# A change to a kernel

A Trainium2 kernel in Tile for eight cores. Each change is traced through the code before it is run; then its result is given, and at the end why.

## The inputs

From the reference program:

~~~python
D_MODEL = 1024
BATCH = 1
SEQ = 512
DEPTH = 2
POOL_WIDTH = 256
POOL_GROUPS = 4
POOL_GROUP_DIM = POOL_WIDTH // POOL_GROUPS
POOL_WINDOWS = (2, 4, 8, 16)
ATTN_HEADS = 4
ATTN_QK_DIM = 64
ATTN_V_DIM = 2 * ATTN_QK_DIM
ATTN_QK_WIDTH = ATTN_HEADS * 2 * ATTN_QK_DIM
ATTN_WIDTH = ATTN_HEADS * ATTN_V_DIM
Q_BLOCK = 128
LRU_WIDTH = 256
LRU_BLOCKS = 4
LRU_BLOCK_DIM = LRU_WIDTH // LRU_BLOCKS
LRU_CONV_WIDTH = 4
LRU_C = 8.0
LRU_DIRECTIONS = 2
N_BRANCH = 3
D_FF = 2816
NORM_EPS = 1e-6
SUBLN_EPS = 1e-5
IN_SPLITS = (POOL_WIDTH, ATTN_QK_WIDTH, ATTN_QK_WIDTH, ATTN_WIDTH, LRU_WIDTH, LRU_WIDTH, N_BRANCH * D_MODEL)
IN_WIDTH = 256 + 512 + 512 + 512 + 256 + 256 + 3 * 1024
kernel_name = "hybrid_pool_diffattn_rglru_encoder"
_first_inputs = setup_float32
_narrow_inputs = setup_float32
~~~

The reference program's inputs, by name, type and shape, before any split over the cores:

~~~text
x: bfloat16 [1, 512, 1024]
ffn1_norm: bfloat16 [2, 1024]
ffn1_w_in: bfloat16 [2, 1024, 5632]
ffn1_w_out: bfloat16 [2, 2816, 1024]
mix_norm: bfloat16 [2, 1024]
w_in: bfloat16 [2, 1024, 5376]
pool_w: bfloat16 [2, 4, 64, 64]
pool_scale: bfloat16 [2, 256]
attn_lambda: bfloat16 [2, 4, 64]
attn_subln: bfloat16 [2, 128]
lru_conv_w: bfloat16 [2, 4, 256]
lru_conv_b: bfloat16 [2, 256]
lru_w_a: bfloat16 [2, 2, 4, 64, 64]
lru_b_a: bfloat16 [2, 2, 256]
lru_w_x: bfloat16 [2, 2, 4, 64, 64]
lru_b_x: bfloat16 [2, 2, 256]
lru_lambda: bfloat16 [2, 2, 256]
w_branch_pool: bfloat16 [2, 256, 1024]
w_branch_attn: bfloat16 [2, 512, 1024]
w_branch_lru: bfloat16 [2, 256, 1024]
merge_bias: bfloat16 [2, 3, 1024]
w_out: bfloat16 [2, 1024, 1024]
ffn2_norm: bfloat16 [2, 1024]
ffn2_w_in: bfloat16 [2, 1024, 5632]
ffn2_w_out: bfloat16 [2, 2816, 1024]
final_norm: bfloat16 [1024]
~~~

## The kernel

This version passes the check below. Parts that the changes do not touch are left out, as marked.

~~~python
import math
import numpy as np
import concourse.bass as bass
from concourse import mybir
AF = mybir.ActivationFunctionType
OP = mybir.AluOpType
AX = mybir.AxisListType
BF = mybir.dt.bfloat16
F32 = mybir.dt.float32
I32 = mybir.dt.int32
GROUPS = [list(range(8))]
ALL8 = ("core_a", "core_b", "hbm")
PAIR4 = ("core_a", "core_b")
D, S, F, L = 1024, 512, 2816, 2
# ... lines 15 to 33 left out
def _consts():
    q = np.arange(S)
    dist = np.abs(q[:, None] - q[None, :]).astype(np.float32)
    bias = np.zeros((8, 128, 2, S), np.float32)
# ... lines 38 to 40 left out
        bias[c] = rows.reshape(2, 128, S).transpose(1, 0, 2)
    band = np.zeros((4, 128, 4, S), np.float32)
# ... lines 43 to 48 left out
        band[g] = m.reshape(4, 128, S).transpose(1, 0, 2)
# ... lines 50 to 62 left out
def kernel(tc, ins, outs):
# ... lines 64 to 87 left out
    ):
        def pst(shape=(128, 512), dt=F32, name="ps"):
            return pp.tile(list(shape), dt, name=name, tag="ps")
        def dma(o, i, eng=None):
            return (eng or nc.sync).dma_start(out=o, in_=i)
        def gated(anchor, fns):
            for k, fn in enumerate(fns):
                r = fn()
                if k == 0 and anchor is not None:
                    tc.add_manual_dep(
                        r.ins, anchor.ins.name,
                        mybir.DependencyInfo(mybir.DependencyClass.Sync, mybir.DependencyReason.DATA),
                        reason="paced load")
        W = {}
        def ffn_loads(key, l):
            wi = fp.tile([128, 8, 2, FC], BF, name=f"wi_{key}{l}", tag="wi")
            wo = fp.tile([128, 3, D], BF, name=f"wo_{key}{l}", tag="wo")
            W[key, l] = (wi, wo)
            src = ins[f"{key}_w_in"][l].rearrange("(t p) f -> p t f", p=128)
            ws = ins[f"{key}_w_out"][l]
            fns = []
            for u in range(2):
                for c in range(2):
                    fns.append(lambda c=c, u=u: dma(wi[:, 4 * c:4 * c + 4, u, :],
                                                    src[:, 4 * c:4 * c + 4, bass.ds(pid * FC + F * u, FC)]))
            fns.append(lambda: dma(wo[:, 0:2, :], ws[0:256, :].rearrange("(t p) d -> p t d", p=128)))
            fns.append(lambda: dma(wo[:96, 2, :], ws[256:352, :]))
            return fns
        def mix_loads(l):
# ... lines 117 to 122 left out
            ba = wp.tile([128, 4, 128], BF, name=f"ba{l}")
            bl = wp.tile([128, 8, 128], BF, name=f"bl{l}")
            wom = wp.tile([128, D], BF, name=f"wom{l}")
# ... lines 126 to 134 left out
            gate = [lambda b=b: dma(wg[:, :, b, :], w[:, :, bass.ds(pid * 128 + 2304 + 1024 * b, 128)])
# ... lines 136 to 143 left out
        for h in range(2):
            dma(xrow[32 * h:32 * h + 32, :], ins["x"][0, bass.ds(pid * 32 + 256 * h, 32), :])
        ident = wp.tile([128, 128], BF, name="ident")
        dma(ident[:], ident_d[:, :], nc.scalar)
        gr = wp.tile([16, 128], BF, name="gr")
        gr2 = wp.tile([40, 128], BF, name="gr2")
        dma(gr[0:16], ins["ffn1_norm"].rearrange("l (t p) -> (l t) p", p=128), nc.scalar)
        ones = wp.tile([128, 128], BF, name="ones")
        nc.vector.memset(ones[:], 1.0 / D)
        pr = wp.tile([32, 128], BF, name="pr")
# ... lines 154 to 172 stand in the diff
        bpr = wp.tile([64, 2, 4, 128], BF, name="bpr")
        for l in range(L):
            dma(pw[:, l], ins["pool_w"][l].rearrange("g c d -> c g d"))
            dma(bpr[:, l], ins["w_branch_pool"][l].rearrange("(g c) d -> c g d", g=4))
        dma(gr2[0:16], ins["mix_norm"].rearrange("l (t p) -> (l t) p", p=128))
        dma(gr2[16:32], ins["ffn2_norm"].rearrange("l (t p) -> (l t) p", p=128))
        dma(gr2[32:40], ins["final_norm"].rearrange("(t p) -> t p", p=128))
        dma(sel[:], sel_d[bass.ds(par, 1)].rearrange("o c d -> (o c) d"))
        fold = wp.tile([64, 32], BF, name="fold")
        dma(fold[:], fold_d[:, :])
# ... lines 183 to 185 left out
        bias = wp.tile([128, 2, S], mybir.dt.float16, name="bias")
        band = wp.tile([128, 4, S], BF, name="band")
# ... lines 188 to 191 left out
        def newton_rsqrt(v, n, tag, iters=2):
            y = ap.tile([128, n], F32, name=f"ny{tag}", tag=f"ny{tag}")
            t = ap.tile([128, n], F32, name=f"nt{tag}", tag=f"nt{tag}")
            nc.vector.tensor_scalar(y[:].bitcast(I32), v.bitcast(I32), -0.5, float(0x5F3759DF),
                                    op0=OP.mult, op1=OP.add)
            yield
            for _ in range(iters):
                nc.vector.tensor_tensor(t[:], y[:], y[:], op=OP.mult)
                yield
                nc.vector.scalar_tensor_tensor(t[:], t[:], -0.5, v, op0=OP.mult, op1=OP.mult)
                yield
                nc.vector.scalar_tensor_tensor(y[:], t[:], 1.5, y[:], op0=OP.add, op1=OP.mult)
                yield
            return y
# ... lines 206 to 208 left out
        last = {}
# ... lines 210 to 212 left out
        def sum_sq(sq):
            ss = sp.tile([128, 64], F32, name="ss", tag="ss")
# ... lines 215 to 218 left out
        def gtiles(h):
            return ([bp.tile([128, 8, 128], BF, name=f"ag{h}{k}", tag=f"ag{h}{k}") for k in range(2)],
                    bp.tile([128, 8, 32], F32, name=f"rs{h}", tag=f"rs{h}"))
        def outs_of(gt):
            return [gt[0][0][:], gt[0][1][:], gt[1][:]]
        def send_x(cc, s, gt, k, xg):
            inc = cc.remote_dma_broadcast_einops(gt[0][k][:], xg[:].rearrange("p t i -> p (t i)"),
                                                 remote_sem=cc.sems[s + k], repeat="R p f -> S p R f")
            cc.wait_inc(cc.sems[s + k], inc, acquire=[gt[0][k][:]])
        def send_r(cc, s, gt, y):
            inc = cc.remote_dma_broadcast_einops(gt[1][:], y, remote_sem=cc.sems[s + 2],
                                                 repeat="R p f -> S p R f")
            cc.wait_inc(cc.sems[s + 2], inc, acquire=[gt[1][:]])
# ... lines 232 to 237 left out
        def exchange(dst, src, stream, **kw):
            with tc.collective(replica_groups=GROUPS, shared_outs=[dst], sems=1, stream=stream) as cc:
                (recv,) = cc.sems
                inc = cc.remote_dma_broadcast_einops(dst, src, remote_sem=recv, **kw)
                cc.wait_inc(recv, inc, acquire=[dst])
        def rtiles(h):
            return [bp.tile([128, 8, 128], BF, name=f"rv{h}{k}", tag=f"rv{h}{k}") for k in range(2)]
        def block(outs_, stream):
            return tc.collective(replica_groups=GROUPS, shared_outs=outs_, sems=len(outs_), stream=stream)
        def send_p(cc, s, r, sa, k):
            inc = cc.remote_dma_broadcast_einops(r[k][:], sa[k][:].rearrange("p s t i -> p s (t i)"),
                                                 remote_sem=cc.sems[s + k], rearrange="R p S f -> S p R f")
            cc.wait_inc(cc.sems[s + k], inc, acquire=[r[k][:]])
        def srcs(h):
            return [bp.tile([128, 8, 4, 32], BF, name=f"sr{h}{k}", tag=f"sr{h}{k}") for k in range(2)]
        def evac(sa, ps, dp, scale):
            o = sa[dp // 2][:, :, 2 * (dp % 2):2 * (dp % 2) + 2, :].rearrange("p s j i -> p j s i")
            i = ps[:].rearrange("p (j s i) -> p j s i", j=2, i=32)
            if dp % 2 == 0:
                r = nc.scalar.activation(o, i, AF.Copy, scale=scale)
# ... lines 258 to 264 stand in the diff
                gt = gtiles(h)
                ctx = block(outs_of(gt), f"s{h}")
                cc = ctx.__enter__()
            xn = ap.tile([128, 8, 32], F32, name=f"x{h}", tag=f"x{h}")
            res["x"] = xn
# ... lines 270 to 288 stand in the diff
                    xg = bp.tile([128, 4, 32], BF, name=f"xg{h}{k}", tag=f"xg{h}{k}")
# ... lines 290 to 302 stand in the diff
                res["xn"] = xo
            else:
                send_r(cc, s, gt, y[:])
                res["g"] = G(gt)
# ... lines 307 to 312 stand in the diff
                    return
        def weave(p, q):
            live = [p, q]
            while live:
                for z in list(live):
                    try:
                        next(z)
                    except StopIteration:
                        live.remove(z)
        def ffn(h, g, key, l, res):
            wi, wo = W[key, l]
            hT = ap.tile([128, 3, 256], BF, name=f"hT{h}", tag=f"hT{h}")
            def mm(ps, u, o, n):
                for t in range(8):
                    last["mm"] = nc.tensor.matmul(ps[:n, :256], lhsT=wi[:, t, u, o:o + n], rhs=g[t],
                                                  start=(t == 0), stop=(t == 7))
            def act(ft, n, pg, pu):
                gt = ap.tile([128, 256], F32, name="gt", tag="gt")
# ... lines 331 to 350 left out
            next(a1)
            p2 = pst(), pst()
            mm(p2[0], 0, 256, 96)
            yield
            run(a1)
            mm(p2[1], 1, 256, 96)
            yield
            run(act(2, 96, *p2))
# ... lines 359 to 368 stand in the diff
                for dp in range(4):
                    for j in range(2):
                        dt = 2 * dp + j
                        nc.tensor.matmul(po[dp][:, 256 * j:256 * j + 256],
                                         lhsT=wo[:96, 2, 128 * dt:128 * dt + 128], rhs=hT[:96, 2],
                                         start=False, stop=True, skip_group_check=True)
                    evac(sa, po[dp], dp, 0.5)
                    if dp % 2:
                        send_p(cc, 0, r, sa, dp // 2)
            res["r"] = r
# ... lines 379 to 381 left out
        def prep():
            pt = pst((128, 32), BF, "pt")
            nc.tensor.transpose(pt[:], pr[:], ident[:32, :32])
            pv = wp.tile([128, 32], F32, name="pv")
# ... lines 386 to 390 left out
            nc.vector.tensor_scalar(t[0][:], lam, -1.0, None, op0=OP.mult)
            lpr = mp.tile([128, 4, 64], F32, name="lpr")
            sm = mp.tile([128, 4], F32, name="lsm")
            for k in range(4):
                nc.vector.tensor_tensor(lpr[:, k], al[:, k // 2, 2 * (k % 2)], al[:, k // 2, 2 * (k % 2) + 1],
                                        op=OP.mult)
            nc.vector.tensor_tensor(t[1][:], t[0][:], lam, op=OP.min)
            nc.vector.tensor_reduce(sm[:], lpr[:], axis=AX.X, op=OP.add)
            nc.scalar.activation(t[2][:], t[1][:], AF.Exp)
            ex = mp.tile([128, 4], F32, name="lex")
# ... lines 401 to 406 stand in the diff
                for g in range(4):
                    nc.tensor.transpose(pt2[:, g], pw[:, l, g], ident[:64, :64])
                pq = mp.tile([64, 8, 96], BF, name=f"pwT{l}")
                nc.gpsimd.memset(pq[:, :, 32:64], 0.0)
                v = pt2[:].rearrange("p g (c i) -> p (g c) i", c=2)
                nc.vector.tensor_copy(pq[:, :, 0:32], v)
                nc.vector.tensor_copy(pq[:, :, 64:96], v)
                pwT.append(pq)
            pc = pst()
            nc.tensor.matmul(pc[:, 0:2], lhsT=sel[:], rhs=pvb[0:64, :], start=True, stop=True)
            dg = wp.tile([64, 8, 128], BF, name="dg")
            bps = [mp.tile([64, 4, 128], BF, name=f"bps{l}") for l in range(L)]
            for l in range(L):
                for j in range(4 * l, 4 * l + 4):
# ... lines 421 to 430 stand in the diff
            for l in range(L):
                nc.vector.tensor_scalar(sub[:, l:l + 1], pv[:, l:l + 1], 1.0 - LAM0[l], None, op0=OP.mult)
            nlam = wp.tile([128, 2], F32, name="nlam")
            for l in range(L):
                nc.vector.tensor_tensor(nlam[:, l:l + 1], ex[:, 2 * l + 1:2 * l + 2], ex[:, 2 * l:2 * l + 1],
                                        op=OP.subtract)
            for l in range(L):
                nc.vector.tensor_scalar(nlam[:, l:l + 1], nlam[:, l:l + 1], -LAM0[l], None, op0=OP.add)
            nc.vector.tensor_scalar(t[5][:], t[3][:], -1.0, None, op0=OP.add)
# ... lines 440 to 448 left out
            sc = wp.tile([64, 2, 2], F32, name="spc")
# ... lines 450 to 455 left out
            for l in range(L):
# ... lines 457 to 464 left out
                P[l] = dict(nlam=nlam[:, l:l + 1], sp=[sc[:, i, l:l + 1] for i in range(2)],
# ... lines 466 to 469 left out
            yield
        def mixer(l, g0, x, r1, res, pace):
            w, p = W["mix", l], P[l]
            g = [g0, None]
            LX = mp.tile([64, 515], BF, name="LX")
# ... lines 475 to 480 stand in the diff
            PT = mp.tile([32, S], BF, name="PT")
            VP = mp.tile([128, 4, 160], BF, name="VP")
            TG = mp.tile([128, 3, S], F32, name="TG")
            XF = mp.tile([128, S], BF, name="XF")
            tr = mp.tile([64, S], F32, name="tr")
            ti = mp.tile([64, S], F32, name="ti")
            aa = mp.tile([64, S], F32, name="aa")
            th = mp.tile([64, S], F32, name="lth")
            hs = mp.tile([64, S], BF, name="hs")
            BL = mp.tile([128, 256], BF, name="BL")
            def add1_mul(eng, o, i0, i1):
                if eng is nc.vector:
                    eng.scalar_tensor_tensor(o, i0, 1.0, i1, op0=OP.add, op1=OP.mult)
                else:
                    eng.tensor_scalar(o, i0, 1.0, None, op0=OP.add)
                    eng.tensor_tensor(o, o, i1, op=OP.mult)
            def proj(h, wt):
                ps = pst()
                for t in range(8):
                    last["mm"] = nc.tensor.matmul(ps[:, :256], lhsT=w[wt][:, t, :], rhs=g[h][t],
                                                  start=(t == 0), stop=(t == 7))
                return ps
            def mulr(h, o, ps, a=0, b=128, sc=None):
                if sc is None:
                    nc.vector.tensor_tensor(o, ps[a:b, :256], g[h].rs[a:b], op=OP.mult)
# ... lines 506 to 512 stand in the diff
            def vt_evac(h, ps):
                vt = ap.tile([128, 256], BF, name="vt", tag="vt")
                mulr(h, vt[:], ps)
                return vt
            def vp_build(h, vt):
                pv = pst((128, 2, 160), BF, "pvt")
                for st in range(2):
                    nc.tensor.transpose(pv[:, st, 0:128], vt[:, 128 * st:128 * st + 128], ident[:])
                    nc.tensor.transpose(pv[:, st, 128:160], PT[:, 256 * h + 128 * st:256 * h + 128 * st + 128],
                                        ident[:32, :32])
                nc.vector.tensor_copy(VP[:, 2 * h:2 * h + 2], pv[:])
            def gate(h, b, ps=None, o=0):
                ps = ps or pst()
                for t in range(8):
                    nc.tensor.matmul(ps[:, o:o + 256], lhsT=w["wg"][:, t, b, :], rhs=g[h][t],
                                     start=(t == 0), stop=(t == 7))
                return ps
            def gate_mul(h, b, ps, o=0):
                nc.vector.tensor_tensor(TG[:, b, 256 * h:256 * h + 256], ps[:, o:o + 256], g[h].rs, op=OP.mult)
            def gate_act(h, b):
# ... lines 533 to 546 stand in the diff
                ps = pst()
                for j in range(4):
                    nc.tensor.matmul(ps[:, :c1 - c0], lhsT=p["dg"][:, j], rhs=LX[:, c0 + j:c1 + j],
                                     start=(j == 0), stop=(j == 3))
                nc.scalar.activation(XF[:, c0:c1], ps[:, :c1 - c0], AF.Identity, bias=p["cb"])
            def lru_gate(k):
                c0, c1 = COL[k]
                ps = pst()
# ... lines 555 to 561 left out
            def lru_i(k, eng):
                c0, c1 = COL[k]
                add1_mul(eng, ti[:, c0:c1], ti[:, c0:c1], XF[0:64, c0:c1])
            def lru_y(k, eng):
                c0, c1 = COL[k]
                eng.tensor_tensor(tr[:, c0:c1], aa[:, c0:c1], aa[:, c0:c1], op=OP.mult)
                add1_mul(eng, tr[:, c0:c1], tr[:, c0:c1], th[:, c0:c1])
            def lru_sq(k):
                c0, c1 = COL[k]
                nc.scalar.activation(th[:, c0:c1], tr[:, c0:c1], AF.Sqrt, scale=0.25)
            def lru_u(k, eng):
                c0, c1 = COL[k]
                eng.tensor_tensor(ti[:, c0:c1], ti[:, c0:c1], th[:, c0:c1], op=OP.mult)
            def scan_f(k):
                c0, c1 = COL[k]
                nc.vector.tensor_tensor_scan(hs[0:32, c0:c1], aa[0:32, c0:c1], ti[0:32, c0:c1],
                                             0.0 if k == 0 else hs[0:32, c0 - 1:c0], op0=OP.mult, op1=OP.add)
            pres = {}
            po1 = post(1, r1, x[1], ("mx", l), pres)
            pl = proj(0, "wl")
# ... lines 582 to 617 stand in the diff
            QT = mp.tile([128, 256], BF, name="QT")
            nc.vector.tensor_copy(QT[:], QF[:, bass.ds(vpar, 256)])
            conv(1)
            Ex, dgs, pss = {}, {}, {}
            def score(qt):
                for m in range(2):
                    ps = pst()
                    nc.tensor.matmul(ps[:], lhsT=QT[64 * m:64 * m + 64, 128 * qt:128 * qt + 128],
                                     rhs=KT[64 * m:64 * m + 64, :], start=True, stop=True)
                    pss[qt, m] = ps
            score(0)
            lru_gate(1)
# ... lines 630 to 641 stand in the diff
                Ex[qt, m] = e, su
            def diag(qt, m):
                e, su = Ex[qt, m]
                rc = mp.tile([128, 1], F32, name=f"rc{qt}{m}")
                nc.vector.reciprocal(rc[:], su[:])
                if m == 1:
                    nc.vector.tensor_tensor(rc[:], rc[:], p["nlam"], op=OP.mult)
                d = mp.tile([128, 128], BF, name=f"dgm{qt}{m}")
                nc.vector.tensor_scalar(d[:], ident[:], rc[:], None, op0=OP.mult)
# ... lines 651 to 677 stand in the diff
                    for m in range(2):
                        nc.tensor.matmul(ps[:, 128 * kt:128 * kt + 128],
                                         lhsT=Ex[qt, m][0][:, 128 * kt:128 * kt + 128], rhs=dgs[qt, m][:],
                                         start=(m == 0), stop=(m == 1))
                wt = ap.tile([128, S], BF, name="wt", tag="wt")
# ... lines 683 to 686 left out
            pa = None
            drs = []
            def att_v(qt, wt):
                po = pst()
                for kt in range(4):
                    nc.tensor.matmul(po[:, :128], lhsT=wt[:, 128 * kt:128 * kt + 128], rhs=VP[:, kt, 0:128],
                                     start=(kt == 0), stop=(kt == 3))
                jk = ap.tile([128, 128], BF, name="jk", tag="jk")
                nc.scalar.activation(jk[:], po[:, :128], AF.Square, accum_out=vs[:, qt:qt + 1])
                nc.scalar.activation(vs[:, qt:qt + 1], vs[:, qt:qt + 1], AF.Sqrt, bias=epst[:], scale=1.0 / 128)
                return po
            def att_n(qt, po):
                nc.vector.tensor_copy(oa[:, qt], po[:, :128])
                y = ap.tile([128, 1], F32, name="ry", tag="ry")
                nc.vector.reciprocal(y[:], vs[:, qt:qt + 1])
# ... lines 702 to 737 stand in the diff
            bctx.__exit__(None, None, None)
            pace(2)
# ... lines 740 to 755 stand in the diff
                    nc.tensor.matmul(ys[h][0][:, :256], lhsT=p["wpl"][a:a + 32, R], rhs=bla[a:a + 32, R, :],
# ... lines 757 to 792 stand in the diff
            for _ in f:
                pass
        x, g = [None, None], [None, None]
        gts = [gtiles(h) for h in range(2)]
        with block([o for gt in gts for o in outs_of(gt)], "b") as cc:
            pgt = pst((128, 16), BF, "pgt")
            nc.tensor.transpose(pgt[:], gr[0:16], ident[:16, :16])
            nc.vector.tensor_copy(gains[:, 0:16], pgt[:])
            pxt = pst((128, 8, 64), BF, "pxt")
            for t in range(8):
                nc.tensor.transpose(pxt[:, t, :], xrow[:, 128 * t:128 * t + 128], ident[:64, :64])
            sq = bp.tile([128, 8, 64], BF, name="sqi")
            nc.scalar.activation(sq[:], pxt[:], AF.Square)
            for h in range(2):
                for k in range(2):
                    a, b = 4 * k, 4 * k + 4
                    xg = bp.tile([128, 4, 32], BF, name=f"xg{h}{k}", tag=f"xg{h}{k}")
                    last["xg"] = nc.vector.tensor_tensor(xg[:], pxt[:, a:b, 32 * h:32 * h + 32],
                                                         gain_bc(("f1", 0), a, b), op=OP.mult)
# ... lines 812 to 817 stand in the diff
            try:
                while True:
                    next(ng)
            except StopIteration as e:
                y = e.value
            for h in range(2):
                send_r(cc, 3 * h, gts[h], y[:, 32 * h:32 * h + 32])
# ... lines 825 to 827 left out
        def unit(h, g, key, l, pend=None, hooks=()):
            res = {}
# ... lines 830 to 847 left out
            if pend:
                until(pend, "R")
            run(f)
            return res["r"]
        mix = {0: mix_loads(0)}
        pp_ = prep()
        next(pp_)
        for l in range(L):
            last_l = l + 1 == L
# ... lines 857 to 863 stand in the diff
                x[1], g[1] = pres["x"], pres["g"]
                gated(last["evac"], mix[1][1])
            q0 = {}
            r1 = unit(1, g[1], "ffn1", l, post(0, r0, x[0], ("mx", l), q0))
            x[0], g[0] = q0["x"], q0["g"]
            def pace(k, l=l):
                if k == 0:
                    if l == 0:
                        gated(last["mm"], mix[0][1][2:] + const_loads[:1])
                    else:
# ... lines 874 to 882 stand in the diff
            q0, q1 = {}, {}
            gts = [gtiles(h) for h in range(2)]
            with block([o for gt in gts for o in outs_of(gt)], "b") as cc:
                a, b = (post(h, mres["r"][h], x[h], ("f2", l), q, cc, 3 * h, gts[h])
# ... lines 887 to 893 stand in the diff
                loads = ffn_loads("ffn1", 1)
                gated(last["xg"], loads[:3])
                mix[1] = mix_loads(1)
            r0 = unit(0, g[0], "ffn2", l)
            if not last_l:
                gated(last["evac"], loads[3:])
            q0, q1 = {}, {}
            nk = ("fin", 0) if last_l else ("f1", l + 1)
            r1 = unit(1, g[1], "ffn2", l, post(0, r0, x[0], nk, q0))
            x[0], g[0] = q0["x"], q0.get("g")
# ... lines 904 to 910 stand in the diff
                for t in range(2):
                    nc.tensor.transpose(po[32 * q:32 * q + 32, t, :], xn[:, 2 * q + t, :], ident[:],
                                        tile_position=(0, 32 * q))
            ob = mp.tile([128, 256], BF, name=f"ob{h}")
            nc.vector.tensor_copy(ob[:], po[:].rearrange("p t i -> p (t i)"))
            og = mp.tile([128, 8, 256], BF, name=f"og{h}", tag=("bla", "ata")[h])
            exchange(og[:], ob[:], f"s{h}", repeat="R p f -> S p R f")
# ... lines 918 to 924 left out
~~~

## The check

Each version is built for the chip and then run in the instruction-level simulator with its race detector on. The run must end, and the outputs must be finite and agree with the reference within bounds. A version can fail by a data race, a semaphore race, a deadlock, NaN or inf, wrong values, a read of memory that it has not written, or a refusal by the build. The simulator fills memory that was never written with NaN and refuses most reads of bytes that still belong to an earlier tile. Tile gives a tile its slot at its first write; tiles of one tag take their slots in the order in which the code first writes them, while other ready work may be reordered; a deadlock over slots is found when the kernel is built.

## Change 1, to the kernel above

~~~diff
--- before.py
+++ after.py
@@ -154,19 +154,21 @@
         nc.vector.memset(pr[:], 0.0)
         epst = wp.tile([128, 1], F32, name="epst")
         nc.vector.memset(epst[:], 1e-5)
+        epsn = wp.tile([128, 1], F32, name="epsn")
+        nc.vector.memset(epsn[:], 1e-6)
+        dmy = wp.tile([128, 1], F32, name="dmy")
         dma(pr[14:16, 0:64], ins["lru_lambda"].rearrange("l a b -> l (a b)"), nc.scalar)
         al = wp.tile([128, 2, 4, 64], BF, name="al")
         dma(al[:], ins["attn_lambda"][:, :, :].unsqueeze(0).to_broadcast([128, 2, 4, 64]), nc.scalar)
         dma(pr[0:2], ins["attn_subln"][:, :], nc.scalar)
         dma(pr[2:10, 0:64], ins["lru_conv_w"].rearrange("l j c -> (l j) c"), nc.scalar)
         dma(pr[10:12, 0:64], ins["lru_conv_b"][:, :], nc.scalar)
+        dma(pr[12:14, 0:64], ins["lru_b_a"].rearrange("l a b -> l (a b)"), nc.scalar)
+        dma(pr[12:14, 64:128], ins["lru_b_x"].rearrange("l a b -> l (a b)"), nc.scalar)
         fw = ffn_loads("ffn1", 0)
-        gated(None, fw[:2])
-        dma(pr[12:14, 0:64], ins["lru_b_a"].rearrange("l a b -> l (a b)"))
-        dma(pr[12:14, 64:128], ins["lru_b_x"].rearrange("l a b -> l (a b)"))
+        gated(None, fw[:4])
         dma(pr[16:24, 0:64], ins["pool_scale"].rearrange("l (g c) -> (l g) c", g=4))
         dma(pr[24:30], ins["merge_bias"].rearrange("l b d -> (l b) d"))
-        gated(None, fw[2:4])
         sel = wp.tile([64, 128], BF, name="sel")
         pw = wp.tile([64, 2, 4, 64], BF, name="pw")
         lw = wp.tile([128, 2, 4, 32], BF, name="lw")
@@ -258,7 +260,7 @@
             else:
                 r = nc.vector.tensor_scalar(o, i, scale, None, op0=OP.mult)
             last["evac"] = r
-        def post(h, r, x, gkey, res, cc=None, s=0, gt=None):
+        def post(h, r, x, gkey, res, cc=None, s=0, gt=None, quick=False):
             fin = gkey[0] == "fin"
             ctx = None
             if not fin and cc is None:
@@ -270,19 +272,19 @@
             sq = bp.tile([128, 8, 32], BF, name=f"sq{h}", tag=f"sq{h}")
             if fin:
                 xf32 = bp.tile([128, 8, 32], F32, name=f"xf{h}", tag=f"xf{h}")
-            for k in range(2):
+            s1 = [bp.tile([128, 4, 128], BF, name=f"s1{h}{k}", tag=f"s1{h}{k}") for k in range(2)]
+            s2 = [bp.tile([128, 2, 128], BF, name=f"s2{h}{k}", tag=f"s2{h}{k}") for k in range(2)]
+            xa = [bp.tile([128, 128], F32, name=f"xa{h}{k}", tag=f"xa{h}{k}") for k in range(2)]
+            def piece(k):
                 a, b = 4 * k, 4 * k + 4
-                s1 = bp.tile([128, 4, 128], BF, name=f"s1{h}", tag=f"s1{h}")
-                nc.vector.tensor_tensor(s1[:], r[k][:, 0:4], r[k][:, 4:8], op=OP.add)
-                yield None
-                s2 = bp.tile([128, 2, 128], BF, name=f"s2{h}", tag=f"s2{h}")
-                nc.vector.tensor_tensor(s2[:], s1[:, 0:2], s1[:, 2:4], op=OP.add)
-                yield None
-                xa = bp.tile([128, 128], F32, name=f"xa{h}", tag=f"xa{h}")
-                nc.vector.tensor_tensor(xa[:], s2[:, 0], x[:, a:b].rearrange("p t i -> p (t i)"), op=OP.add)
-                yield None
-                nc.vector.tensor_tensor(xn[:, a:b].rearrange("p t i -> p (t i)"), s2[:, 1], xa[:], op=OP.add)
-                yield None
+                nc.vector.tensor_tensor(s1[k][:], r[k][:, 0:4], r[k][:, 4:8], op=OP.add)
+                yield
+                nc.vector.tensor_tensor(s2[k][:], s1[k][:, 0:2], s1[k][:, 2:4], op=OP.add)
+                yield
+                nc.vector.tensor_tensor(xa[k][:], s2[k][:, 0], x[:, a:b].rearrange("p t i -> p (t i)"), op=OP.add)
+                yield
+                nc.vector.tensor_tensor(xn[:, a:b].rearrange("p t i -> p (t i)"), s2[k][:, 1], xa[k][:], op=OP.add)
+                yield
                 if fin:
                     nc.vector.tensor_tensor(xf32[:, a:b], xn[:, a:b], gain_bc(gkey, a, b), op=OP.mult)
                 else:
@@ -290,13 +292,33 @@
                     last["xg"] = nc.vector.tensor_tensor(xg[:], xn[:, a:b], gain_bc(gkey, a, b), op=OP.mult)
                     send_x(cc, s, gt, k, xg)
                 nc.scalar.activation(sq[:, a:b], xn[:, a:b], AF.Square)
-                yield "AB"[k]
+                yield
+            pa, pb = piece(0), piece(1)
+            next(pa)
+            yield None
+            next(pa)
+            yield None
+            for _ in range(3):
+                next(pb)
+                yield None
+                next(pa)
+                yield "A" if _ == 0 else None
+            next(pb)
+            yield None
+            next(pb)
+            yield "B"
             ss = sum_sq(sq)
             yield "S"
-            v = ap.tile([128, 32], F32, name=f"v{h}", tag=f"v{h}")
-            nc.vector.tensor_scalar(v[:], ss[:, 0:32], 1e-6, None, op0=OP.add)
-            yield None
-            y = yield from newton_rsqrt(v[:], 32, f"n{h}")
+            if quick:
+                y = ap.tile([128, 32], F32, name=f"v{h}", tag=f"v{h}")
+                nc.scalar.activation(y[:], ss[:, 0:32], AF.Sqrt, bias=epsn[:])
+                yield None
+                nc.vector.reciprocal(y[:], y[:])
+            else:
+                v = ap.tile([128, 32], F32, name=f"v{h}", tag=f"v{h}")
+                nc.vector.tensor_scalar(v[:], ss[:, 0:32], 1e-6, None, op0=OP.add)
+                yield None
+                y = yield from newton_rsqrt(v[:], 32, f"n{h}")
             if fin:
                 xo = bp.tile([128, 8, 32], BF, name=f"xo{h}", tag=f"xo{h}")
                 nc.vector.tensor_tensor(xo[:], xf32[:], y[:].unsqueeze(1).broadcast_to([128, 8, 32]), op=OP.mult)
@@ -307,6 +329,16 @@
             if ctx:
                 ctx.__exit__(None, None, None)
             yield "R"
+        def steps(*fns):
+            for f in fns:
+                f()
+                yield
+        def table(fn):
+            nc.scalar.activation(dmy[:], epst[:], fn)
+        def warm(n):
+            ps = pst()
+            for _ in range(n):
+                nc.tensor.matmul(ps[:, :128], lhsT=ones[:], rhs=ones[:], start=True, stop=True)
         def until(gen, label):
             for v in gen:
                 if v == label:
@@ -359,10 +391,10 @@
             r, sa = rtiles(h), srcs(h)
             with block([t[:] for t in r], f"s{h}") as cc:
                 po = [pst() for _ in range(4)]
-                for dp in range(4):
-                    for j in range(2):
-                        dt = 2 * dp + j
-                        for ft in range(2):
+                for ft in range(2):
+                    for dp in range(4):
+                        for j in range(2):
+                            dt = 2 * dp + j
                             nc.tensor.matmul(po[dp][:, 256 * j:256 * j + 256],
                                              lhsT=wo[:, ft, 128 * dt:128 * dt + 128], rhs=hT[:, ft],
                                              start=(ft == 0 and j == 0), stop=False, skip_group_check=True)
@@ -401,6 +433,7 @@
             nc.scalar.activation(ex[:], sm[:], AF.Exp)
             nc.vector.tensor_scalar(t[3][:], t[2][:], 1.0, None, op0=OP.add)
             nc.scalar.activation(t[4][:], t[3][:], AF.Ln)
+            yield
             pwT = []
             for l in range(L):
                 pt2 = pst((64, 4, 64), BF, "pt2")
@@ -421,10 +454,9 @@
                     nc.gpsimd.tensor_scalar(dg[:, j], sel[:], pv[0:64, 2 + j:3 + j], None, op0=OP.mult)
                 for g in range(4):
                     c = 16 + 4 * l + g
-                    nc.gpsimd.tensor_scalar(bps[l][:, g], bpr[:, l, g], pv[0:64, c:c + 1], None, op0=OP.mult)
+                    nc.vector.tensor_scalar(bps[l][:, g], bpr[:, l, g], pv[0:64, c:c + 1], None, op0=OP.mult)
             cb = wp.tile([128, 2], F32, name="cb")
             nc.vector.tensor_copy(cb[:], pc[:, 0:2])
-            yield
             hb = wp.tile([128, 32], F32, name="hb")
             nc.vector.tensor_scalar(hb[:], pv[:], 0.5, None, op0=OP.mult)
             sub = wp.tile([128, 2], F32, name="sub")
@@ -475,6 +507,7 @@
             nc.gpsimd.memset(LX[:, 0:2], 0.0)
             nc.gpsimd.memset(LX[:, 514:515], 0.0)
             GL = mp.tile([128, 256], F32, name="GL")
+            nc.gpsimd.memset(GL[:], 0.0)
             GG = mp.tile([128, 256], F32, name="GG")
             KT = mp.tile([128, S], BF, name="KT")
             QF = mp.tile([128, S], BF, name="QF")
@@ -506,7 +539,8 @@
                 else:
                     nc.vector.scalar_tensor_tensor(o, ps[a:b, :256], sc, g[h].rs[a:b], op0=OP.mult, op1=OP.mult)
             def lx_evac(h, ps):
-                mulr(h, LX[:, 2 + 256 * h:258 + 256 * h], ps, 0, 64)
+                last["lx"] = nc.vector.tensor_tensor(LX[:, 2 + 256 * h:258 + 256 * h], ps[0:64, :256],
+                                                     g[h].rs[0:64], op=OP.mult)
             def lp_evac(h, ps):
                 mulr(h, GL[64 * h + 32:64 * h + 64, :], ps, 64, 96)
                 mulr(h, PT[:, 256 * h:256 * h + 256], ps, 96, 128)
@@ -533,14 +567,12 @@
                 v = TG[:, b, 256 * h:256 * h + 256]
                 nc.scalar.activation(v, v, AF.Tanh, bias=p["mb"][b], scale=0.5)
             U = mp.tile([128, 256], F32, name="gu")
-            def gelu_a(h):
-                a, b = 64 * h + 32, 64 * h + 64
-                nc.scalar.activation(U[a:b], GL[a:b], AF.Square, scale=math.sqrt(0.044715))
-                add1_mul(nc.gpsimd, U[a:b], U[a:b], GL[a:b])
-            def gelu_b(h):
-                a, b = 64 * h + 32, 64 * h + 64
-                nc.scalar.activation(U[a:b], U[a:b], AF.Tanh, scale=math.sqrt(2.0 / math.pi))
-                add1_mul(nc.gpsimd, GG[a:b], U[a:b], GL[a:b])
+            def gelu_a():
+                nc.scalar.activation(U[:], GL[:], AF.Square, scale=math.sqrt(0.044715))
+                add1_mul(nc.gpsimd, U[:], U[:], GL[:])
+            def gelu_b():
+                nc.scalar.activation(U[:], U[:], AF.Tanh, scale=math.sqrt(2.0 / math.pi))
+                add1_mul(nc.gpsimd, GG[:], U[:], GL[:])
             COL = [(0, 255), (255, 512)]
             def conv(k):
                 c0, c1 = COL[k]
@@ -582,36 +614,43 @@
             pace(0)
             lx_evac(0, pl)
             pk = proj(0, "wk")
-            lp_evac(0, pl)
-            mulr(0, KT[:, 0:256], pk)
             pq = proj(0, "wq")
             conv(0)
             until(po1, "A")
-            mulr(0, QF[:, 0:256], pq, sc=0.125)
+            mulr(0, KT[:, 0:256], pk)
             lru_gate(0)
             pv_ = proj(0, "wv")
             until(po1, "B")
+            table(AF.Exp)
             lru_a(0)
+            until(po1, "S")
             g00 = gate(0, 0)
-            until(po1, "S")
-            vt = vt_evac(0, pv_)
-            lru_y(0, nc.vector)
-            lru_sq(0)
-            until(po1, "R")
+            keep = {}
+            table(AF.Sqrt)
+            def vt0():
+                keep["vt"] = vt_evac(0, pv_)
+            weave(po1, steps(
+                lambda: mulr(0, QF[:, 0:256], pq, sc=0.125),
+                lambda: mulr(0, PT[:, 0:256], pl, 96, 128),
+                vt0,
+                lambda: lru_y(0, nc.vector),
+                lambda: lru_sq(0),
+                lambda: table(AF.Exp),
+                lambda: vp_build(0, keep["vt"])))
             lru_i(0, nc.gpsimd)
             lru_u(0, nc.gpsimd)
+            mulr(0, GL[32:64, :], pl, 64, 96)
             res["x1"] = pres["x"]
             g[1] = pres["g"]
-            vp_build(0, vt)
             gate_mul(0, 0, g00)
             bla = mp.tile([128, 8, 256], BF, name="bla", tag="bla")
             ata = mp.tile([128, 8, 256], BF, name="ata", tag="ata")
             bctx = block([bla[:], ata[:]], "b")
             cc = bctx.__enter__()
             pl = proj(1, "wl")
-            pace(1)
             pk = proj(1, "wk")
             lx_evac(1, pl)
+            pace(1)
             pq = proj(1, "wq")
             mulr(1, KT[:, 256:512], pk)
             mulr(1, QF[:, 256:512], pq, sc=0.125)
@@ -630,12 +669,10 @@
             score(1)
             lru_a(1)
             pv_ = proj(1, "wv")
-            lp_evac(1, pl)
             def soft(qt, m):
-                sc = ap.tile([128, S], F32, name="sc", tag="sc")
+                sc = pss[qt, m]
                 mn = ap.tile([128, 1], F32, name="mn", tag="mn")
-                nc.vector.tensor_tensor_reduce(sc[:], pss[qt, m][:], bias[:, qt], -1.0, 1e30, OP.add, OP.min,
-                                               mn[:])
+                nc.vector.tensor_tensor_reduce(sc[:], sc[:], bias[:, qt], -1.0, 1e30, OP.add, OP.min, mn[:])
                 e = mp.tile([128, S], BF, name=f"e{qt}{m}")
                 su = mp.tile([128, 1], F32, name=f"su{qt}{m}")
                 nc.scalar.activation(e[:], sc[:], AF.Exp, bias=mn[:], scale=-1.0, accum_out=su[:])
@@ -651,27 +688,20 @@
                 dgs[qt, m] = d
             soft(0, 0)
             soft(0, 1)
+            lp_evac(1, pl)
+            gelu_a()
             soft(1, 0)
             soft(1, 1)
-            gelu_a(0)
-            gelu_a(1)
-            gelu_b(0)
-            gelu_b(1)
+            lru_y(1, nc.vector)
+            gelu_b()
+            table(AF.Sqrt)
+            lru_sq(1)
+            diag(0, 0)
+            diag(0, 1)
+            lru_i(1, nc.vector)
             vt = vt_evac(1, pv_)
             g01 = gate(0, 1)
             gate(0, 2, g01, 256)
-            vp_build(1, vt)
-            diag(0, 0)
-            diag(0, 1)
-            lru_i(1, nc.gpsimd)
-            lru_y(1, nc.vector)
-            lru_sq(1)
-            pq = pst()
-            for h in range(2):
-                sts = (0, 1, 2) if h == 0 else (1, 2, 3)
-                for i, st in enumerate(sts):
-                    nc.tensor.matmul(pq[64 * h:64 * h + 32, :256], lhsT=VP[:, st, 128:160],
-                                     rhs=band[:, st, 256 * h:256 * h + 256], start=(i == 0), stop=(i == 2))
             def att_t(qt):
                 ps = pst()
                 for kt in range(4):
@@ -702,36 +732,44 @@
                 dr = ap.tile([128, 128], BF, name="dr", tag="dr")
                 nc.vector.tensor_scalar(dr[:], ident[:], y[:], None, op0=OP.mult)
                 drs.append(dr)
-            scan_f(0)
             wt0 = att_t(0)
+            vp_build(1, vt)
             diag(1, 0)
             diag(1, 1)
+            scan_f(0)
             lru_u(1, nc.vector)
             nc.vector.tensor_tensor_scan(hs[32:64, ::-1], aa[32:64, ::-1], ti[32:64, ::-1], 0.0,
                                          op0=OP.mult, op1=OP.add)
-            scan_f(1)
             wt1 = att_t(1)
             po0 = att_v(0, wt0)
+            pq = pst()
+            for h in range(2):
+                sts = (0, 1, 2) if h == 0 else (1, 2, 3)
+                for i, st in enumerate(sts):
+                    nc.tensor.matmul(pq[64 * h:64 * h + 32, :256], lhsT=VP[:, st, 128:160],
+                                     rhs=band[:, st, 256 * h:256 * h + 256], start=(i == 0), stop=(i == 2))
+            scan_f(1)
+            po1_ = att_v(1, wt1)
             att_n(0, po0)
-            g10 = gate(1, 0)
-            po1_ = att_v(1, wt1)
             att_n(1, po1_)
+            table(AF.Silu)
             plr = pst()
             for h in range(2):
                 nc.tensor.matmul(plr[64 * h + 32:64 * h + 64, :256], lhsT=fold[:],
                                  rhs=hs[:, 256 * h:256 * h + 256], start=True, stop=True)
-            for h in range(2):
-                nc.vector.tensor_copy(BL[64 * h:64 * h + 32, :], pq[64 * h:64 * h + 32, :256])
-            for h in range(2):
-                a, b = 64 * h + 32, 64 * h + 64
-                nc.vector.tensor_tensor(BL[a:b, :], plr[a:b, :256], GG[a:b, :], op=OP.mult)
             AT = mp.tile([128, 256], BF, name="AT")
             pa = pst()
             for qt in range(2):
                 nc.tensor.matmul(pa[:, 128 * qt:128 * qt + 128], lhsT=oa[:, qt], rhs=drs[qt][:],
                                  start=True, stop=True)
             nc.scalar.activation(AT[:], pa[:, :256], AF.Copy, scale=p["sub"])
-            for k, (dst, sr) in enumerate(((bla, BL), (ata, AT))):
+            for h in range(2):
+                nc.vector.tensor_copy(BL[64 * h:64 * h + 32, :], pq[64 * h:64 * h + 32, :256])
+            for h in range(2):
+                a, b = 64 * h + 32, 64 * h + 64
+                nc.vector.tensor_tensor(BL[a:b, :], plr[a:b, :256], GG[a:b, :], op=OP.mult)
+            g10 = gate(1, 0)
+            for k, (dst, sr) in ((1, (ata, AT)), (0, (bla, BL))):
                 inc = cc.remote_dma_broadcast_einops(dst[:], sr[:], remote_sem=cc.sems[k],
                                                      repeat="R p f -> S p R f")
                 cc.wait_inc(cc.sems[k], inc, acquire=[dst[:]])
@@ -740,16 +778,22 @@
             rr, sas = [rtiles(h) for h in range(2)], [srcs(h) for h in range(2)]
             actx = block([t[:] for r in rr for t in r], "c")
             cc = actx.__enter__()
+            gate_act(0, 0)
+            gate_mul(0, 1, g01)
+            gate_act(0, 1)
+            gate_mul(0, 2, g01, 256)
+            gate_act(0, 2)
             gate(1, 1, g10, 256)
             g12 = gate(1, 2)
-            gate_mul(0, 1, g01)
-            gate_mul(0, 2, g01, 256)
             gate_mul(1, 0, g10)
+            gate_act(1, 0)
             gate_mul(1, 1, g10, 256)
-            gate_mul(1, 2, g12)
-            for h, b in ((0, 0), (0, 2), (0, 1), (1, 0), (1, 2), (1, 1)):
-                gate_act(h, b)
+            gate_act(1, 1)
             ys = [(pst(), pst()) for _ in range(2)]
+            for h in range(2):
+                for j in range(4):
+                    nc.tensor.matmul(ys[h][0][:, 256:512], lhsT=w["ba"][:, j], rhs=ata[:, 2 * j + h, :],
+                                     start=(j == 0), stop=(j == 3))
             for R in range(8):
                 for h in range(2):
                     a = 64 * h
@@ -757,36 +801,42 @@
                                      start=(R == 0), stop=(R == 7))
                     nc.tensor.matmul(ys[h][1][:, :256], lhsT=w["bl"][a + 32:a + 64, R],
                                      rhs=bla[a + 32:a + 64, R, :], start=(R == 0), stop=(R == 7))
-            for h in range(2):
-                for j in range(4):
-                    nc.tensor.matmul(ys[h][0][:, 256:512], lhsT=w["ba"][:, j], rhs=ata[:, 2 * j + h, :],
-                                     start=(j == 0), stop=(j == 3))
             mgs = [ap.tile([128, 3, 256], BF, name="mg", tag="mg") for _ in range(2)]
-            def merge_pl(h):
-                mg = mgs[h]
-                for b, yy in ((0, ys[h][0]), (2, ys[h][1])):
-                    nc.vector.scalar_tensor_tensor(mg[:, b], TG[:, b, 256 * h:256 * h + 256], 1.0, yy[:, :256],
-                                                   op0=OP.add, op1=OP.mult)
-                nc.vector.tensor_tensor(mg[:, 0], mg[:, 0], mg[:, 2], op=OP.add)
             def merge_a(h):
-                mg = mgs[h]
-                nc.vector.scalar_tensor_tensor(mg[:, 1], TG[:, 1, 256 * h:256 * h + 256], 1.0,
+                nc.vector.scalar_tensor_tensor(mgs[h][:, 0], TG[:, 1, 256 * h:256 * h + 256], 1.0,
                                                ys[h][0][:, 256:512], op0=OP.add, op1=OP.mult)
-                nc.vector.tensor_tensor(mg[:, 0], mg[:, 0], mg[:, 1], op=OP.add)
-            merge_pl(0)
+            def merge_p(h, b=0, k=0):
+                nc.vector.scalar_tensor_tensor(mgs[h][:, 1 + k], TG[:, b, 256 * h:256 * h + 256], 1.0,
+                                               ys[h][k][:, :256], op0=OP.add, op1=OP.mult)
+                nc.vector.tensor_tensor(mgs[h][:, 0], mgs[h][:, 0], mgs[h][:, 1 + k], op=OP.add)
+            def merge_l(h):
+                merge_p(h, 2, 1)
+            def wom(h, dp):
+                ps = pst()
+                for j in range(2):
+                    dt = 2 * dp + j
+                    nc.tensor.matmul(ps[:, 256 * j:256 * j + 256], lhsT=w["wom"][:, 128 * dt:128 * dt + 128],
+                                     rhs=mgs[h][:, 0], start=True, stop=True)
+                return ps
+            def put(h, dp, ps):
+                evac(sas[h], ps, dp, 0.5)
+                if dp % 2:
+                    send_p(cc, 2 * h, rr[h], sas[h], dp // 2)
             merge_a(0)
-            merge_pl(1)
+            merge_p(0)
+            merge_l(0)
             merge_a(1)
-            for h in range(2):
-                for dp in range(4):
-                    ps = pst()
-                    for j in range(2):
-                        dt = 2 * dp + j
-                        nc.tensor.matmul(ps[:, 256 * j:256 * j + 256], lhsT=w["wom"][:, 128 * dt:128 * dt + 128],
-                                         rhs=mgs[h][:, 0], start=True, stop=True)
-                    evac(sas[h], ps, dp, 0.5)
-                    if dp % 2:
-                        send_p(cc, 2 * h, rr[h], sas[h], dp // 2)
+            q0 = [wom(0, dp) for dp in range(3)]
+            gate_mul(1, 2, g12)
+            gate_act(1, 2)
+            put(0, 0, q0[0])
+            put(0, 1, q0[1])
+            merge_p(1)
+            put(0, 2, q0[2])
+            put(0, 3, wom(0, 3))
+            merge_l(1)
+            for dp in range(4):
+                put(1, dp, wom(1, dp))
             actx.__exit__(None, None, None)
             res["r"] = rr
         def run(f):
@@ -812,6 +862,7 @@
                     send_x(cc, 3 * h, gts[h], k, xg)
             gated(last["xg"], fw[4:])
             ss = sum_sq(sq)
+            warm(32)
             v = ap.tile([128, 64], F32, name="vi")
             nc.vector.tensor_scalar(v[:], ss[:], 1e-6, None, op0=OP.add)
             ng = newton_rsqrt(v[:], 64, "ni")
@@ -857,7 +908,8 @@
             if l == 0:
                 r0 = unit(0, g[0], "ffn1", 0, None,
                           [lambda: gated(last["mm"], mix[0][0] + const_loads[1:]),
-                           lambda: next(pp_), lambda: next(pp_)])
+                           lambda: next(pp_)])
+                next(pp_)
                 gated(last["evac"], mix[0][1][:2])
             else:
                 r0 = unit(0, g[0], "ffn1", l, pend)
@@ -874,9 +926,9 @@
                         gated(last["mm"], mix[1][2])
                 if k == 1:
                     if l == 0:
-                        gated(last["mm"], mix[0][2] + ffn_loads("ffn2", 0))
+                        gated(last["lx"], mix[0][2] + ffn_loads("ffn2", 0))
                     else:
-                        gated(last["mm"], ffn_loads("ffn2", 1))
+                        gated(last["lx"], ffn_loads("ffn2", 1))
             mres = {}
             mixer(l, g[0], x, r1, mres, pace)
             x[1] = mres["x1"]
@@ -887,7 +939,9 @@
                         for h, q in ((0, q0), (1, q1)))
                 until(a, "A")
                 until(a, "B")
+                warm(10)
                 until(a, "S")
+                warm(10)
                 weave(a, b)
             x, g = [q0["x"], q1["x"]], [q0["g"], q1["g"]]
             if not last_l:
@@ -904,7 +958,9 @@
             if not last_l:
                 gated(last["evac"], mix[1][0])
             pres = q1
-            pend = post(1, r1, x[1], nk, q1)
+            pend = post(1, r1, x[1], nk, q1, quick=last_l)
+            if last_l:
+                table(AF.Sqrt)
         def finish(h, xn):
             po = pst((128, 2, 128), BF, "po")
             for q in range(4):
~~~

### Trace

1. The hunks, in the diff's order.
 - Setup: `epsn` and `dmy` are added, two `pr[12:14]` loads move to the scalar queue, and `fw[:4]` goes in one batch.
 - `post`: `s1`, `s2`, `xa` get tags per `k`, two `piece` generators interleave, and a `quick` root is added.
 - Helpers `steps`, `table`, `warm`.
 - `ffn`: loop order over `po[0..3]`.
 - `prep`: one yield moves, and `bps` goes to vector.
 - `mixer`: `GL` memset, `last["lx"]`, full-height gelu, a new order, softmax in place in PSUM, sends swapped, merges split.
 - Driver: warm calls, one hook fewer, new anchors, `quick=last_l`.

2. Setup. `epsn` is memset before any `table` or `quick` reader. `dmy` is only written, by ScalarE. The `pr[12:14]` loads still follow `nc.vector.memset(pr[:], 0.0)` and precede `prep`. `fw[:4]` plus the later `gated(last["xg"], fw[4:])` cover all six loads.

3. Do the `piece` generators run out early? Each has five yields: s1, s2, xa, xn, sq. `pa` takes 2 steps, then 3 in the loop; `pb` takes 3, then 2. That is 5 each, so no StopIteration. Trip 0 gives `pb` s1 and `pa` xa; trip 1 `pb` s2 and `pa` xn; trip 2 `pb` xa and `pa` the send and square. "A" now comes after `pa`'s xa, before its send, but its users only pace on it. `sum_sq(sq)` follows both squares. Separate `s1[k]`, `s2[k]`, `xa[k]` keep the halves apart.

4. `quick`: `y` is sqrt(ss + 1e-6), then its reciprocal; `newton_rsqrt` approximates the same quantity. It serves only the final post, and both operands are [128,32] fp32. The yields before "R" differ in number, but the final post is simply run to its end.

5. Does the new `ffn` order break accumulation? `po[dp]` are four tiles. For ft=0, j=0 `start` clears the bank's bits and writes columns 0-255; ft=0, j=1 finds clear bits and overwrites 256-511; ft=1 and then the 96-row pass add to both. The Trainium skill's PSUM page states exactly this: a clear covers the whole bank, and a later group on disjoint columns overwrites where bits are clear. No second `start` falls in the bank, so the sums hold.

6. `prep`: the driver made three `next` calls before (one at top, two in hooks) and makes three now (top, hook, after the unit). One yield moves ahead of `pwT`; the total is unchanged. One yield is in omitted lines. `P` is completed by the `next(pp_)` after `unit(0, ...)`, and its printed reader `mixer` comes later. `bps` on VectorE reads SBUF operands starting at partition 0.

7. Late binding in `steps`: the lambdas use `pl`, `pv_`, `pq`, `vt`. `weave` exhausts both generators before `pl = proj(1, "wl")`, so they see the h=0 tiles. Inside, PT half 0 and `vt` precede `vp_build(0, keep["vt"])`, which reads both. `lru_y(0)` precedes `lru_sq(0)`, and `lru_i`, `lru_u` follow. `po1` runs to its end, so `pres["g"]` and the block's exit are in place before block "b" opens.

8. GL: the new `gelu_a` reads all 128 partitions. Rows 32-63 come from `mulr(0, GL[32:64, :], pl, 64, 96)`, rows 96-127 from `lp_evac(1, pl)`, both before `gelu_a()`. Rows 0-31 and 64-95 hold the memset's zero, so there is no unwritten read. `U` is fully written by Square and `GG` by `gelu_b`. PT half 1 also comes from `lp_evac(1, pl)`, before `vp_build(1, vt)`.

9. `soft` in place: `sc = pss[qt, m]`; VectorE reads one PSUM input and an fp16 SBUF bias, and writes fp32 to PSUM. The skill's PSUM page allows one PSUM tensor input and 4-byte writes. Exp then reads the same tile on ScalarE, a dependence that Tile tracks.

10. LRU for k=1: `lru_y`, `lru_sq`, `lru_i`, then `lru_u`; the reverse scan follows `lru_u(1)`. `scan_f(0)` precedes `scan_f(1)`, whose seed is column 254 of `hs`. The moved `pq` matmuls follow both `vp_build` calls, so all four VP blocks exist.

11. PSUM slots, eight banks at most. At score time: `pl`, four `pss`, `pv_`, a temporary from `lru_gate`. At the attention tail: `g01`, `po0`, `pq`, `po1_`, `plr`, `pa`, `g10`, seven even if none retires. At the merge: `g12`, four `ys`, three `q0` make eight. Does the third `wom` wait on something issued after it? `merge_p(0)` and `merge_l(0)` come before `q0` and free both h=0 `ys` tiles; `gate_mul(1, 2, g12)` waits on no `wom`. `wom(0,3)` comes after three evacuations. No cycle forms; the pool's slot count is in omitted lines.

12. Merge: `mg[:,0]` is written by `merge_a`; `merge_p` puts b=0 in slot 1 and `merge_l` puts b=2, `ys[h][1]` in slot 2, adding each. The `gate_act` calls cover all six (h, b), (1,2) before `merge_l(1)`. In `ys[h][0]`, the complete `ba` group at 256-511 precedes the `wpl` `start`, which clears bits but no data.

13. Sends: k=1 carries AT to `ata` with `cc.sems[1]`, k=0 carries BL to `bla` with `cc.sems[0]`; the pairing with `block([bla[:], ata[:]], "b")` is kept, and every core runs the same order. AT and BL are both written before the loop.

14. `pace(1)` now follows `lx_evac(1, pl)`, so `last["lx"]` exists and belongs to this layer. `proj(1, "wk")`, now ahead of it, reads a weight that `proj(0, "wk")` already used.

15. `warm` writes a PSUM tile nobody reads, from initialised `ones`. Growth is 4 KiB per buffer in `bp` against 2 KiB per removed `sc` buffer; the total cannot be formed.

16. The riskiest new access is the full-height gelu read of GL, closed by `nc.gpsimd.memset(GL[:], 0.0)`; next is the eight-bank merge, closed by merges issued ahead of `q0`. No fault follows from the printed lines, so the forecast is a pass, with slot counts and SBUF room as the remaining doubt.

Verdict before the run: it passes the check (chance of passing: 77 in 100).

### Result

The version passed the check.

## Why change 1 passed

A near version read memory that it had not written, or went out of bounds:

~~~text
concourse.bass_interp.WorkerFailure: Worker process crashed during simulation: 1 (exit code 1), 2 (exit code 1), 3 (exit code 1), 4 (exit code 1), 5 (exit code 1), 6 (exit code 1), 7 (exit code 1), 8 (exit code 1)
Worker 1 raised RuntimeError: Attempt to read data for sbuf tensor GL_2020 (id: 346) accessed memory that's potentially conflicting with
- GL_709 (line 509, id: 120)
(The other workers' errors are in this exception's `raised`, and on stderr.)
~~~

From that version to this one:

~~~diff
--- before.py
+++ after.py
@@ -508,6 +508,5 @@
             nc.gpsimd.memset(LX[:, 514:515], 0.0)
             GL = mp.tile([128, 256], F32, name="GL")
-            if l == 0:
-                nc.gpsimd.memset(GL[:], 0.0)
+            nc.gpsimd.memset(GL[:], 0.0)
             GG = mp.tile([128, 256], F32, name="GG")
             KT = mp.tile([128, S], BF, name="KT")
~~~

The riskiest change is the gelu widened to full height: `nc.scalar.activation(U[:], GL[:], AF.Square, scale=math.sqrt(0.044715))` reads all 128 partitions of `GL`. The projections fill only half of them: `mulr(0, GL[32:64, :], pl, 64, 96)` and, for h=1, `lp_evac` into rows 96 to 127. Rows 0 to 31 and 64 to 95 have one writer, `nc.gpsimd.memset(GL[:], 0.0)`.

`mixer` runs once per layer, and each call makes a new tile with `GL = mp.tile([128, 256], F32, name="GL")`. The near version guarded the memset with `if l == 0:`. Its run stopped on a read of `GL_2020` that was "potentially conflicting with" `GL_709`. The message places `GL_709` at line 509, which by the diff's numbering is that `mp.tile` line. With two layers, `GL_2020` is the second layer's tile, whose unwritten rows still belonged to the first layer's. The reader is likely `gelu_a`; the message names no instruction.

The deciding rule comes from the check's text and the message: the simulator refuses most reads, through a new tile, of bytes that still belong to an earlier one, even where the old value was a zero. The unconditional memset writes every row of every layer's tile before the gelu. The earlier per-half gelu read only rows that the projections had written.

On a chip. No chip run of this version is shown, and a pass in the simulator leaves that open.

The trace in hindsight. The forecast was right. Step 8 decided it: it named both unwritten row ranges and the memset that fills them. It did not say that `mixer` makes a fresh `GL` per layer, the point on which the near version failed; the unconditional line covers it.

Step 11 counts too many at the merge in "`g12`, four `ys`, three `q0` make eight". Each `wom(0, dp)` reads `mgs[0][:, 0]`, which `merge_l(0)` finishes only after both h=0 `ys` tiles have been read, so at most six of those eight are live together. Its lists at score time and at the tail stand as upper counts of seven each.

Step 2 speaks of a `table` reader of `epsn`, but `table` reads `epst`, which is also memset in the setup; only the `quick` path reads `epsn`. Neither slip touches the verdict.

Steps 6, 11 and 15 leaned on left-out lines: one `prep` yield, the pool's slot count and the SBUF total. The pass settles that the build found room and no slot cycle.

To carry over. When an operation is widened from the written partitions to the whole tile, check that the remaining partitions are written in every instance of that tile, each layer's included, since a fresh tile does not inherit the earlier one's zeros.
